# A change to a kernel

A Trainium2 kernel in raw Bass. Each change is traced through the code before it is run; then its result is given, and at the end why.

## The inputs

From the reference program:

~~~python
D_MODEL = 1024
BATCH = 1
SEQ = 128
DEPTH = 2
DEC_BATCH = 1
DEC_SEQ = 512
PAST_LEN = 128
GRID_W = 64
RET_HEADS = 4
RET_DK = 128
RET_DV = 256
RET_QK_W = RET_HEADS * RET_DK
RET_V_W = RET_HEADS * RET_DV
RET_CHUNK = 128
NA_HEADS = 8
NA_DH = 64
NA_W = NA_HEADS * NA_DH
NA_WIN_H = 8
NA_WIN_W = 16
Q_BLOCK = 128
D_FF = -(-8 * D_MODEL // (3 * 256)) * 256
ROPE_BASE = 10000.0
EPS = 1e-6
IN_WIDTHS = (RET_QK_W, RET_QK_W, RET_V_W, RET_V_W, NA_W, NA_W, NA_W)
IN_WIDTH = sum(IN_WIDTHS)
kernel_name = 'hybrid_retention_natten_diffusion_step'
_drawn_inputs = setup_inputs
def setup_inputs(seed: int = 0) -> dict:
    key = jax.random.key(seed)
    ks = jax.random.split(key, 24)
    f32 = jnp.float32
    nrm = lambda k, shape, s: jax.random.normal(k, shape, f32) * s
    gamma0 = 1.0 - 2.0 ** (-5.0 - np.arange(RET_HEADS, dtype=np.float32))
    logit0 = jnp.asarray(np.log(gamma0 / (1.0 - gamma0)), f32)
    return {
        'x_prompt': nrm(ks[0], (BATCH, SEQ, D_MODEL), 1.0),
        'x_sample': nrm(ks[1], (DEC_BATCH, DEC_SEQ, D_MODEL), 1.0),
        'cache_na_k': nrm(ks[2], (DEC_BATCH, DEPTH, PAST_LEN, NA_HEADS, NA_DH), 1.0),
        'cache_na_v': nrm(ks[3], (DEC_BATCH, DEPTH, PAST_LEN, NA_HEADS, NA_DH), 1.0),
        'state_ret': nrm(ks[4], (DEC_BATCH, DEPTH, 2, RET_HEADS, RET_DK, RET_DV), 0.5),
        'c': nrm(ks[5], (DEC_BATCH, D_MODEL), 1.0),
        'c_ctx': nrm(ks[6], (D_MODEL,), 1.0),
        'w_ada': nrm(ks[7], (DEPTH, D_MODEL, 6 * D_MODEL), 0.5 * D_MODEL ** -0.5),
        'b_ada': nrm(ks[8], (DEPTH, 6 * D_MODEL), 0.01),
        'norm_pre_mix': 1.0 + nrm(ks[9], (DEPTH, D_MODEL), 0.05),
        'norm_post_mix': 1.0 + nrm(ks[10], (DEPTH, D_MODEL), 0.05),
        'norm_pre_ffn': 1.0 + nrm(ks[11], (DEPTH, D_MODEL), 0.05),
        'norm_post_ffn': 1.0 + nrm(ks[12], (DEPTH, D_MODEL), 0.05),
        'w_in': nrm(ks[13], (DEPTH, D_MODEL, IN_WIDTH), D_MODEL ** -0.5),
        'ret_decay_logit': logit0[None, None, :] + nrm(ks[14], (DEPTH, 2, RET_HEADS), 0.1),
        'ret_gn_gain': 1.0 + nrm(ks[15], (DEPTH, RET_V_W), 0.05),
        'na_rpb': nrm(ks[16], (DEPTH, NA_HEADS, 2 * NA_WIN_H - 1, 2 * NA_WIN_W - 1), 0.02),
        'w_ret_out': nrm(ks[17], (DEPTH, RET_V_W, D_MODEL), RET_V_W ** -0.5),
        'w_na_out': nrm(ks[18], (DEPTH, NA_W, D_MODEL), NA_W ** -0.5),
        'w_gate': nrm(ks[19], (DEPTH, D_MODEL, 2 * D_MODEL), D_MODEL ** -0.5),
        'w_o': nrm(ks[20], (DEPTH, D_MODEL, D_MODEL), D_MODEL ** -0.5),
        'w_ffn_gate': nrm(ks[21], (DEPTH, D_MODEL, D_FF), D_MODEL ** -0.5),
        'w_ffn_up': nrm(ks[22], (DEPTH, D_MODEL, D_FF), D_MODEL ** -0.5),
        'w_ffn_down': nrm(ks[23], (DEPTH, D_FF, D_MODEL), D_FF ** -0.5),
    }
def setup_inputs(seed=0):
    import zlib
    import numpy as np
    out = dict(_drawn_inputs(seed))
    spreads = {}
    factors = {'norm_post_ffn': 2.787, 'na_rpb': 45.981}
    for name, (base, spread) in spreads.items():
        noise = np.random.default_rng([zlib.crc32(name.encode()), seed]).standard_normal(out[name].shape)
        drawn = base * np.exp(spread * noise) if base else spread * noise
        out[name] = __import__('jax').numpy.asarray(drawn.astype(out[name].dtype))
    for name, factor in factors.items():
        out[name] = (out[name] * factor).astype(out[name].dtype)
    return out
~~~

## The kernel

This version passes the check below. Parts that the changes do not touch are left out, as marked.

~~~python
from contextlib import ExitStack
import numpy as np
import concourse.bass as bass
from concourse import mybir
P = 128
D = 1024
KD = D // P
NS, NP_ = 512, 128
T = NS + NP_
HALF = T // 2
DEPTH = 2
RH, DV = 4, 256
# ... lines 13 to 15 left out
DFF = 2816
FB = DFF // 256
# ... lines 18 to 21 left out
TILES = T // P
# ... lines 23 to 27 left out
SEVEN, SIX = 2, 6
# ... lines 29 to 53 left out
        self.step, self.count = step, 0
    def add(self, n=1):
        self.count += n * self.step
    def value(self, more=0):
        return self.count + more * self.step
class Units(Tally):
# ... lines 60 to 70 left out
    def get(self):
        self.eng.wait_ge(self.ready, self.count + 1)
        return self.tile()
    def release(self, instruction):
        instruction.then_inc(self.free[self.count % 2], 1)
        self.add()
    def wait_released(self, back):
        self.eng.wait_ge(self.free[(self.count - back) % 2], (self.count - back) // 2 + 1)
def build(nc, x_in, w_main, w_first, w_ada, params, decay, state_in, ctx_k, ctx_v, biases, ccol, cvec,
# ... lines 80 to 82 left out
    with ctx:
# ... lines 84 to 96 left out
        hmh = fixed("hmh", [P, KD, T], F32R)
        hml = fixed("hml", [P, KD, T], F32R)
# ... lines 99 to 128 left out
        Z = top[0]
# ... lines 130 to 138 left out
        B = KD * T * 4
        merged = at("merged", [P, KD, T], Z)
        mix = at("mix", [P, TILES, D], Z)
# ... lines 142 to 221 left out
        hidh = f0("hidh", [P, 2, 2, T], F32R); hidl = f0("hidl", [P, 2, 2, T], F32R)
# ... lines 223 to 225 left out
        hmh_w, hml_w = (at(f"{n}_w", [P, KD, T], i * B) for i, n in enumerate(("hmh", "hml")))
        twhole = [at(f"t{i + 1}w", [P, 4, HALF], tm.p + (2 * i + 1) * 4 * HALF * 4) for i in range(2)] + [None] +                 [at("t4w", [P, 4, HALF], csb_at + 4 * HALF * 4)]
        tsum = [[tm(f"t1{n}", [P, 4, HALF], F32R)[:, :, :] for n in "hl"], [tm(f"t2{n}", [P, 4, HALF], F32R)[:, :, :] for n in "hl"],
                [m[:, 0:4, HALF:T] for m in (hmh, hml)],
                [at(f"t4{n}", [P, 4, HALF], csb_at + i * 4 * HALF * 4, F32R)[:, :, :] for i, n in enumerate("hl")]]
        whole_sums = [twhole[0][:, :, :], twhole[1][:, :, :], hml_w[:, 0:4, HALF:T], twhole[3][:, :, :]]
# ... lines 232 to 239 left out
        sigs = [sig, pm("sig1", [P, T])]
# ... lines 241 to 254 left out
        ss_ready, rt_ready, rr_ready, xn_ready, xs_ready = sems("ss_ready rt_ready rr_ready xn_ready xs_ready")
        tr_ready, tr_free, hmh_ready, hm_ready, z_ready, zh_ready, hm0_ready = sems("tr_ready tr_free hmh_ready hm_ready z_ready zh_ready hm0_ready")
        wo_done, gm_ready, rows_out, gains_in = sems("wo_done gm_ready rows_out gains_in")
        yv_ready, ysd_ready, yn_scaled, x_saved, x_back = sems("yv_ready ysd_ready yn_scaled x_saved x_back")
# ... lines 259 to 271 left out
        hid_hi, hid_ready = sems("hid_hi hid_ready")
        seven_done, seven_copied, seven_added, seven_gate, seven_up = sems("seven_done seven_copied seven_added seven_gate seven_up")
        ws_full, ws_hi, ws_ready, ts_full, ts_hi, ts_ready = sems("ws_full ws_hi ws_ready ts_full ts_hi ts_ready")
        block = ctx.enter_context(nc.Block())
        def f32(ap):
            return ap.bitcast(F32)
        def halves(ap):
            return ap.rearrange("p (a b) -> p a b", a=2)
        def flat(ap):
            return ap.rearrange("p a b -> p (a b)")
# ... lines 282 to 303 left out
        AV_HALF = [(slice(256, 512), slice(0, 256)), (slice(0, 384), slice(256, T))]
# ... lines 305 to 324 left out
        def _(pe):
# ... lines 326 to 344 left out
            def slab(cols):
# ... lines 346 to 348 left out
                hi, lo = (t[slot[i]][:, :].rearrange("p (k n) -> p k n", n=cols) for t in (wh, wl))
# ... lines 350 to 352 left out
            def column(wait_chunk=None):
                w, _, _ = slab(P)
                linear(w, (hmh, hml), KD, wait_chunk)
                slab_over()
            def values():
                parts = [slab(256)[1:] for _ in range(2)]
                for tiles in (range(4), range(4, 5)):
                    u = U.take()
                    for t in tiles:
                        out = u[:, t % 4 // 2, t % 2 * 256:t % 2 * 256 + 256]
                        for k in range(KD):
                            a = [m[:, k, t * P:(t + 1) * P] for m in (hmh, hml)]
                            hi, lo = parts[k // 4]
# ... lines 366 to 368 left out
            def turn_tile():
# ... lines 370 to 375 left out
                of = xu[:, i, :] if i < TILES else xs[i % 2][:, :]
# ... lines 377 to 436 left out
            for l in range(DEPTH):
# ... lines 438 to 626 left out
                def mixer_part(u, t, ks):
                    cols = slice(t * P, (t + 1) * P)
                    for k in ks:
# ... lines 630 to 632 left out
                        hi, lo = parts[k]
# ... lines 634 to 655 left out
                def down_tile(u, b, t, weights, first, last):
                    for n in range(2):
                        hi, lo = weights[n]
# ... lines 659 to 662 left out
                def down(b):
                    pe.wait_ge(hid_ready, downs.value(1) * 2)
# ... lines 665 to 670 left out
                def seven(r):
# ... lines 672 to 686 left out
                    pe.wait_ge(ts_ready, 2)
# ... lines 688 to 697 left out
                    pe.wait_ge(ts_ready, 4)
# ... lines 699 to 705 left out
                def gate_up(b):
                    if l < DEPTH - 1 or b < SEVEN:
                        for _ in range(4):
                            column()
                    else:
                        for n in range(2):
                            seven((b - SEVEN) * 2 + n)
# ... lines 713 to 715 left out
                for b in range(1, FB - 1):
                    gate_up(b)
                    down(b - 1)
                gate_up(FB - 1)
                pe.wait_ge(hid_ready, downs.value(1) * 2)
                weights = [slab(512)[1:] for _ in range(2)]
                units = []
                for t in range(2):
                    units.append(U.take())
                    U.add()
                    down_tile(units[t], FB - 2, t, weights, True, False)
                pe.wait_ge(hid_ready, downs.value(2) * 2)
                last_weights = [slab(512)[1:] for _ in range(2)]
                for t in range(2):
                    down_tile(units[t], FB - 1, t, last_weights, False, True).then_inc(unit_ready, 1)
                for t in range(2, TILES):
                    u = U.take()
                    down_tile(u, FB - 2, t, weights, True, False)
                    if l < DEPTH - 1:
                        turn_tile()
                    U.give(down_tile(u, FB - 1, t, last_weights, False, True))
# ... lines 737 to 759 left out
        def _(g):
            g.memset(epsc[:, :], EPS).then_inc(const_set, 1)
            g.dma_start(x[:, :, :], x_in).then_inc(x_back, 16)
            for to, of in ((lt[:, 5, :], decay), (ident[:, :], ident_in), (par[:, :, :], params), (zpos[:, :], zpos_in)):
                g.dma_start(to, of).then_inc(early_in, 16)
            g.wait_ge(first_in[KD - 1], 16)
            for to, of in ((rel[:, :], rel_in), (pos[:, :, :], pos_in), (rope[:, :, :], rope_in)):
                g.dma_start(to, of).then_inc(const_in, 16)
# ... lines 768 to 775 left out
            for l in range(DEPTH):
                if l:
                    g.wait_ge(hm_ready, 4 * l * TILES)
                    g.dma_start(x_keep, x[:, :, :]).then_inc(x_saved, 16)
# ... lines 780 to 811 left out
                if l == 0:
                    g.wait_ge(gm_ready, 1)
                    for n, of in enumerate((gm1, gm2)):
                        for i in range(2):
                            g.dma_start(g_rows[0, n, i].rearrange("(c p) -> p c", p=P), of[:, 0, :, i], allow_slow_non_contiguous=True).then_inc(rows_out, 16)
                    g.wait_ge(rows_out, 64)
                g.wait_ge(merged_ready, l * 2 * KD + 2 * KD)
                gains_on_all(0)
                if l:
                    g.wait_ge(x_saved, l * 16)
# ... lines 822 to 831 stand in the diff
                    modulation(ADA)
                    g.wait_ge(ada_done, DEPTH * ADA - 2 * KD)
                gains_on_all(1)
                if l == DEPTH - 1:
                    g.wait_ge(seven_done, 7 * (last_gate + 1) + 3)
                    g.dma_start(x[:, :, :], x_keep).then_inc(x_back, 16)
                if l == 0:
                    g.wait_ge(gm_ready, 2)
                    for n, of in enumerate((gm1, gm2)):
                        for i in range(2):
                            g.dma_start(g_rows[1, n, i].rearrange("(c p) -> p c", p=P), of[:, 1, :, i], allow_slow_non_contiguous=True).then_inc(rows_out, 16)
                    g.wait_ge(rows_out, 128)
            for t in range(TILES):
                g.wait_ge(xn_ready, 3 * TILES + t + 1)
# ... lines 846 to 852 left out
        def _(act):
            U = Units(act, unit, unit_ready, unit_free)
            slabs, heads, lins, squares, tiles, hids = (Tally() for _ in range(6))
            def split(n=1):
                for _ in range(n):
                    i = slabs.count
                    if i < SLABS:
                        act.wait_ge(w_in[slot[i]], turn_of[i] * 16)
                        act.activation(wh[slot[i]][:, :], raw[slot[i]][:, :], ACT.Copy).then_inc(w_hi[slot[i]], 1)
                        slabs.add()
            def hi_of_unit(out, view, scale=1.0):
                act.activation(out, view, ACT.Copy, scale=scale).then_inc(unit_hi, 1)
            def root(of, spare, ss, rt, t):
                act.activation(spare, of, ACT.Square, accum_out=ss[:, t:t + 1]).then_inc(ss_ready, 1)
# ... lines 867 to 869 left out
            def modulated(t, scale, shift):
# ... lines 871 to 882 left out
                act.activation(hmh[:, 0:4, t * P:(t + 1) * P], zs[:, 0:4, :], ACT.Copy).then_inc(hmh_ready, 1)
                if by_two(i):
                    act.wait_ge(zv_ready, halves_of(i))
                act.activation(hmh[:, 4:8, t * P:(t + 1) * P], zs[:, 4:8, :], ACT.Copy).then_inc(hmh_ready, 1)
# ... lines 887 to 910 left out
            for c in range(KD):
                act.wait_ge(z_ready, c + 1)
                act.activation(hmh[:, c, :], xt[:, c, :], ACT.Copy).then_inc(zh_ready, 1)
            split(2)
            act.wait_ge(const_in, CONSTS)
            for l in range(DEPTH):
                for h in range(RH):
# ... lines 918 to 929 left out
                    for n, (to, sw, scale) in enumerate(((qs, qsw, 1.0), (ks, ksw, K_SCALE))):
                        u = U.get()
                        for of, part in whole(u, to[:, :], l and h == 0):
                            a = act.activation(part, of, ACT.Copy, scale=scale)
                        U.release(a)
                        if l or h or n:
                            split()
                        act.drain()
# ... lines 938 to 941 left out
                    for n, (to, of) in enumerate(((qh, qs), (kh, ks))):
                        act.wait_ge(roped, heads.count * 2 + n + 1)
                        act.activation(to[:, :], of[:, :], ACT.Copy).then_inc(qk_hi, 1)
# ... lines 945 to 960 left out
                    act.drain()
# ... lines 962 to 994 left out
                for j in range(2):
# ... lines 996 to 1007 left out
                    act.drain()
# ... lines 1009 to 1019 left out
                for to, scale in ((nqk[0][0], -Q_SCALE), (nqk[0][2], 1.0)):
                    u = U.get()
                    if scale == 1.0:
                        keys_of_context(l * NPAIR, u[:, 1, 192:HALF])
                    hi_of_unit(halves(to[:, :]), u[:, :, 0:HALF], scale)
                    U.add()
                    split(1 if scale != 1.0 else 2)
                for n in range(2):
                    ps = slice(n * 2, n * 2 + 2)
                    u = U.get()
# ... lines 1030 to 1034 left out
                    u = U.get()
# ... lines 1036 to 1049 left out
                def half_column(p, h):
                    view = lin[:, lins.count % 2, 0:HALF]
                    act.wait_ge(lin_ready, lins.count + 1)
                    if p == NPAIR - 1:
                        act.activation(gate4[:, h // 2, h % 2 * HALF:(h % 2 + 1) * HALF], view, ACT.Copy).then_inc(lin_free[lins.count % 2], 1)
                    else:
                        if h == 3:
                            keys_of_context(l * NPAIR + p + 1, view[:, 192:HALF])
                        act.activation(nqk[(p + 1) % 2][h // 2 * 2][:, h % 2 * HALF:(h % 2 + 1) * HALF], view, ACT.Copy,
# ... lines 1059 to 1068 left out
                for i in range(STEPS + 3):
# ... lines 1070 to 1085 left out
                    for q, half in sums_at(i):
                        of, cols = AV_HALF[half]
                        for hh in range(2):
# ... lines 1089 to 1092 left out
                            act.activation(avs[there, cols], av[here, hh, of], ACT.Copy).then_inc(av_half, 1)
# ... lines 1094 to 1106 left out
                for J in range(2):
                    for n in range(2 if J == 0 else 0, 4):
                        u = U.get()
                        U.release(act.activation(halves(gate4[:, n, :]), u[:, :, 0:HALF], ACT.Sigmoid))
# ... lines 1111 to 1121 left out
                for t in range(TILES + 1):
                    if t == TILES - 1:
                        split(3)
                    if t < TILES:
                        u = U.get()
                        root(u[:, :, :], halves(t1[t % 2][:, :]), ss1, rt1, t)
                        U.add()
                    if t >= 1:
                        modulated(t - 1, am2[:, l], mod[:, l, SH2:SH2 + KD])
                    if t < TILES:
# ... lines 1132 to 1137 stand in the diff
                        act.wait_ge(hid_ready, hids.count)
# ... lines 1139 to 1151 stand in the diff
                        act.wait_ge(w_in[slot[i]], turn_of[i] * 16)
                        act.activation(wh[slot[i]][:, :], raw[slot[i]][:, :], ACT.Copy).then_inc(w_hi[slot[i]], 1)
                    elif part == 1:
                        act.wait_ge(ws_full, r + 1)
                        act.activation(wh[slot[i + 1]][:, :], raw[slot[i + 1]][:, :], ACT.Copy).then_inc(w_hi[slot[i + 1]], 1)
                    else:
                        act.activation(wsum[r % 2][0][:, :, :], wwhole[r % 2][:, :, :], ACT.Copy).then_inc(ws_hi, 1)
                        slabs.add(2)
# ... lines 1160 to 1164 left out
                def seven_block(b):
                    r = (b - SEVEN) * 2
                    pair_high(r + 1, 0)
                    seven_copy(r)
                    for part in (1, 2):
                        pair_high(r + 1, part)
                    split(2)
                    for n in range(2):
                        act.wait_ge(seven_added, 7 * r + 7)
# ... lines 1174 to 1180 stand in the diff
                        act.wait_ge(seven_up, r + n + 1)
                        act.activation(hidh[:, b % 2, n, :], sigs[n][:, :], ACT.Copy).then_inc(hid_hi, 1)
# ... lines 1183 to 1210 stand in the diff
                        U.add()
                        U.wait_released(1)
                        if l == 0 and t >= 2:
                            act.wait_ge(tr_ready, tiles.count)
                        root(mix[:, t, :], xs[(tiles.count + min(t, 1)) % 2][:, :], ss1, rt1, t)
                    if l == 0 and t >= 1:
                        modulated(t - 1, am1[:, 1], mod[:, 1, SH1:SH1 + KD])
                    if l == 0 and t < TILES:
                        act.wait_ge(xn_ready, TILES + t + 1)
                        root(x[:, t, :], mix[:, t, :], ss2, rt2, t)
# ... lines 1221 to 1223 left out
        def _(dve):
            U = Units(dve, unit, unit_ready, unit_free)
            slabs, heads, lins, roots, hids, tiles, tiles_z, his, adas, layer, lows, merges = (Tally() for _ in range(12))
            def split(n=1):
                for _ in range(n):
                    i = slabs.count
                    if i < SLABS:
                        dve.wait_ge(w_hi[slot[i]], turn_of[i])
                        dve.tensor_tensor(wl[slot[i]][:, :], raw[slot[i]][:, :], f32(wh[slot[i]][:, :]), ALU.subtract)\
                           .then_inc(w_lo[slot[i]], 1)
                        slabs.add()
            def low_of_merged(c):
                merges.add()
                dve.wait_ge(m_hi, merges.count)
                lo(ml[:, c, :], merged[:, c, :], mh[:, c, :]).then_inc(m_ready, 1)
            def lo(out, full, hi):
                return dve.tensor_tensor(out, full, f32(hi), ALU.subtract)
# ... lines 1241 to 1248 left out
            def residual(of, to, t):
                inverse(rr1, rt1, t)
                a = dve.scalar_tensor_tensor(out=to, in0=of, scalar=rr1[:, t:t + 1], in1=gains[:, 1 if t == TILES - 1 else 0, :],
                                             op0=ALU.mult, op1=ALU.mult)
                return a
            def add_residual(of, t):
                dve.drain()
                dve.tensor_tensor(x[:, t, :], x[:, t, :], of, ALU.add).then_inc(xn_ready, 1)
# ... lines 1257 to 1264 left out
            def modulated(t, scale, shift):
# ... lines 1266 to 1276 left out
                for half in (slice(0, 4), slice(4, 8)):
                    lows.add()
                    dve.wait_ge(hmh_ready, lows.count)
                    lo(hml[:, half, t * P:(t + 1) * P], zs[:, half, :], hmh[:, half, t * P:(t + 1) * P]).then_inc(hm_ready, 1)
                tiles_z.add()
            def decays():
                dve.tensor_scalar(lt[:, 2, :], lt[:, 5, :], -1.0, None, ALU.mult)
                dve.drain()
# ... lines 1285 to 1287 left out
                dve.drain()
                dve.reciprocal(lt[:, 2, :], lt[:, 2, :])
                dve.drain()
                dve.tensor_tensor(lt[:, 2, :], lt[:, 0, :], lt[:, 2, :], ALU.mult)
                dve.drain()
                dve.tensor_tensor(lt[:, 3, :], lt[:, 2, :], lt[:, 2, :], ALU.mult)
                dve.drain()
                dve.tensor_scalar(lt[:, 4, :], lt[:, 3, :], 1.0 / 15, None, ALU.mult)
                for n in (13, 11, 9, 7, 5, 3):
                    dve.drain()
                    dve.scalar_tensor_tensor(out=lt[:, 4, :], in0=lt[:, 4, :], scalar=1.0 / n, in1=lt[:, 3, :], op0=ALU.add, op1=ALU.mult)
                dve.drain()
                dve.scalar_tensor_tensor(out=lt[:, 4, :], in0=lt[:, 4, :], scalar=1.0, in1=lt[:, 2, :], op0=ALU.add, op1=ALU.mult)
                dve.tensor_scalar(lt[:, 5, :], lt[:, 5, :], 0.0, None, ALU.min)
                dve.drain()
                dve.scalar_tensor_tensor(out=lg[:, :], in0=lt[:, 4, :], scalar=-2.0, in1=lt[:, 5, :], op0=ALU.mult, op1=ALU.add)
                dve.drain()
                dve.tensor_scalar(nlg[:, :], lg[:, :], -1.0, None, ALU.mult)
                dve.drain()
            def modulation(n):
                for _ in range(n):
# ... lines 1309 to 1312 left out
                    for which in range(2):
                        dve.drain()
# ... lines 1315 to 1319 left out
            def scales(l, parts):
                dve.drain()
                for out, part, gain, plus in parts:
                    a = dve.scalar_tensor_tensor(out=out[:, l], in0=mod[:, l, part:part + KD, :], scalar=plus,
# ... lines 1324 to 1326 left out
                dve.drain()
# ... lines 1328 to 1332 left out
            def head_stats():
# ... lines 1334 to 1337 left out
                dve.drain()
# ... lines 1339 to 1341 left out
            def head_scaled():
                dve.wait_ge(ysd_ready, heads.count)
                dve.reciprocal(y_rs[:, :], y_sd[:, :])
                dve.drain()
# ... lines 1346 to 1348 left out
            def head_norm(h):
                u = U.get()
                if h == 0 and layer.count:
                    dve.wait_ge(x_saved, layer.count * 16)
# ... lines 1353 to 1372 left out
            for half in range(2):
                of = slice(half * KD, half * KD + KD)
# ... lines 1375 to 1378 left out
            for c in range(KD + 1):
# ... lines 1380 to 1384 left out
                if c >= 1:
                    dve.wait_ge(zh_ready, c)
                    lo(hml[:, c - 1, :], xt[:, c - 1, :], hmh[:, c - 1, :]).then_inc(hm0_ready, 1)
            split(2)
            dve.wait_ge(const_in, CONSTS)
            for l in range(DEPTH):
                for h in range(RH):
                    at_f, at_b = (l * 2 * RH + d * RH + h for d in range(2))
                    dve.tensor_scalar(dst[:, :], rel[:, :], nlg[:, at_b:at_b + 1], None, ALU.mult)
                    dve.drain()
# ... lines 1395 to 1403 left out
                    for n, (a, b) in enumerate(((qs, qsw), (ks, ksw))):
# ... lines 1405 to 1412 left out
                        dve.drain()
                        dve.tensor_tensor(a[:, 0:NS], a[:, 0:NS], b[:, :], ALU.add).then_inc(roped, 1)
                    for n, (to, of, hi) in enumerate(((ql, qs, qh), (kl, ks, kh))):
                        dve.wait_ge(qk_hi, heads.count * 2 + n + 1)
                        lo(to[:, :], of[:, :], hi[:, :]).then_inc(qk_ready, 1)
# ... lines 1418 to 1421 left out
                    lo(qdl[:, 1, :], ksw[:, :], qdh[:, 1, :]).then_inc(qd_ready, 1)
# ... lines 1423 to 1431 left out
                    lo(s0l[:, :, :], s0r[:, :, :], s0h[:, :, :]).then_inc(s0_ready, 1)
# ... lines 1433 to 1438 left out
                    def p_lo(n):
# ... lines 1440 to 1442 left out
                        lo(pl[:, i * NS:i * NS + w], pst[:, n % 2, 0:w], ph[:, i * NS:i * NS + w]).then_inc(p_ready, 1)
# ... lines 1444 to 1446 left out
                    lo(kzl[:, :, :], kz[:, :, :], kzh[:, :, :]).then_inc(kz_ready, 1)
                    p_lo(0)
                    p_lo(1)
                    dve.drain()
# ... lines 1451 to 1455 left out
                    dve.drain()
# ... lines 1457 to 1461 left out
                def low_parts(of):
                    for c in of:
                        dve.wait_ge(yr_hi, l * KD + c + 1)
                        lo(yrl[:, c, :], yret[:, c, :], yrh[:, c, :]).then_inc(yr_ready, 1)
# ... lines 1466 to 1486 left out
                dve.drain()
                dve.memset(flag[:, :], 0.0).then_inc(merged_ready, KD)
                for to, hi, scale in ((nqk[0][1], nqk[0][0], -Q_SCALE), (nqk[0][3], nqk[0][2], 1.0)):
                    u = U.get()
                    wait_hi()
                    U.release(dve.scalar_tensor_tensor(out=halves(to[:, :]), in0=u[:, :, 0:HALF], scalar=scale,
                                                       in1=f32(halves(hi[:, :])), op0=ALU.mult, op1=ALU.subtract))
                    split(1 if scale != 1.0 else 2)
                for n in range(2):
                    ps = slice(n * 2, n * 2 + 2)
                    wait_hi()
                    u = U.get()
                    for a in range(2):
                        for b in range(2):
                            a_ = lo(nv[:, 2 * a:2 * a + 2, ps, LO[b], :], heads_of(u[:, a, :])[:, :, :, b, :],
                                    nv[:, 2 * a:2 * a + 2, ps, HI[b], :])
                    U.release(a_)
                    wait_hi()
                    u = U.get()
                    U.release(lo(nv[:, 4, ps, 1:3, :], heads_of(u[:, 0, 0:256])[:, 0], nv[:, 4, ps, 0::3, :]))
                    if n == 0:
                        split(2)
                        dve.wait_ge(cv_hi, l + 1)
                        lo(cvl, heads_of(cvr[:, :], 4)[:, 0], cvh).then_inc(cv_ready, 1)
                        dve.wait_ge(ck_hi, l + 1)
                        lo(ckl[:, :, :], ckr[:, :, :], ckh[:, :, :]).then_inc(ck_ready, 1)
                lin, av = U.tile(), U.tile(1)
                dve.drain()
                def half_column(p, h):
                    if p < NPAIR - 1:
                        hi, to = (nqk[(p + 1) % 2][h // 2 * 2 + i][:, h % 2 * HALF:(h % 2 + 1) * HALF] for i in range(2))
                        dve.wait_ge(lin_hi, l * 12 + p * 4 + h + 1)
                        dve.scalar_tensor_tensor(out=to, in0=lin[:, lins.count % 2, 0:HALF], scalar=-Q_SCALE if h < 2 else 1.0,
                                                 in1=f32(hi), op0=ALU.mult, op1=ALU.subtract).then_inc(lin_free[lins.count % 2], 1)
                    lins.add()
                def turned_low(i, hh):
# ... lines 1523 to 1526 left out
                    lo(to, tp[hh][:, 0:n], hi).then_inc(pt_ready, 1)
# ... lines 1528 to 1533 left out
                for i in range(STEPS + 3):
# ... lines 1535 to 1555 left out
                    for q, half in sums_at(i):
                        of, cols = AV_HALF[half]
                        for hh in range(2):
                            rows = slice(64 * hh, 64 * hh + 64)
                            dve.wait_ge(av_half, (l * NPAIR + q) * 4 + half * 2 + hh + 1)
                            dve.tensor_tensor(yna[rows, q, cols], av[rows, hh, of], avs[rows, cols], ALU.add).then_inc(av_free, 1)
                    if i in SPLIT_AT:
                        split()
                for c in range(NPAIR):
                    dve.wait_ge(yn_hi, l * NPAIR + c + 1)
                    lo(ynl[:, c, :], yna[:, c, :], ynh[:, c, :]).then_inc(yn_ready, 1)
# ... lines 1567 to 1569 left out
                for J in range(2):
# ... lines 1571 to 1577 left out
                    for c in range(4):
                        dve.drain()
                        u = U.get()
                        U.wait_released(min(c + 2, 4) if J == 0 else 4)
                        U.release(dve.tensor_tensor(halves(mtmp[:, :]), u[:, :, 0:HALF], halves(gate4[:, c, :]), ALU.mult))
                        dve.drain()
# ... lines 1584 to 1597 left out
                for t in range(TILES + 1):
                    if t == TILES - 1:
                        split(3)
                    if t < TILES:
                        u = U.get()
                        dve.wait_ge(gains_in, (2 * l + 1) * 16)
                        U.release(residual(flat(u[:, :, :]), t1[t % 2][:, :], t))
                        dve.wait_ge(x_back, (l + 2) * 16)
                        add_residual(t1[t % 2][:, :], t)
                    if t >= 1:
                        modulated(t - 1, am2[:, l], mod[:, l, SH2:SH2 + KD])
# ... lines 1609 to 1618 stand in the diff
                        U.wait_released(1)
                        for part, to in whole(u, sig[:, :], b == 0 and n == 0):
                            a = dve.tensor_tensor(to, part, to, ALU.mult)
                        U.release(a)
                        hids.add()
# ... lines 1624 to 1629 stand in the diff
                    if r >= 2:
                        dve.wait_ge(seven_done, 7 * (r - 1))
                    for n in range(2):
                        dve.wait_ge(w_in[slot[i + n]], turn_of[i + n] * 16)
                    (a11, a12), (a21, a22) = ([raw[slot[i + n]][:, h * 512:h * 512 + 512] for h in range(2)] for n in range(2))
                    s1, s2_, s4 = (wwhole[r % 2][:, n, :] for n in range(3))
                    dve.tensor_tensor(s1, a21, a22, ALU.add)
                    dve.tensor_tensor(a21, a11, a21, ALU.subtract)
                    dve.drain()
                    dve.tensor_tensor(s2_, s1, a11, ALU.subtract)
                    dve.drain()
                    dve.tensor_tensor(s4, a12, s2_, ALU.subtract).then_inc(ws_full, 1)
                def pair_low(r, part):
                    i = slabs.count
                    if part < 2:
                        dve.wait_ge(ws_full, r + 1)
                        j = slot[i + part]
                        dve.wait_ge(w_hi[j], turn_of[i + part])
                        lo(wl[j][:, :], raw[j][:, :], wh[j][:, :]).then_inc(w_lo[j], 1)
                    else:
                        dve.wait_ge(ws_hi, r + 1)
                        hi, low = wsum[r % 2]
                        lo(low[:, :, :], wwhole[r % 2][:, :, :], hi[:, :, :]).then_inc(ws_ready, 1)
                        slabs.add(2)
                def seven_add(r, n, a, out, after=None):
                    dve.wait_ge(seven_done, 7 * r + n + 1)
# ... lines 1656 to 1661 stand in the diff
                        pair_low(r + 1, part)
                    for g, (i, to) in enumerate(((r, sigs), (r + 1, (usum[:, 0:T], usum[:, T:])))):
                        dve.wait_ge(seven_copied, i + 1)
                        seven_add(i, 1, c1[i % 2], u2[:, :], 0)
# ... lines 1666 to 1724 stand in the diff
                    if l < DEPTH - 1 or b < SEVEN:
# ... lines 1726 to 1737 stand in the diff
                        break
                    for t in range(TILES):
                        u = U.get()
                        if b == 1:
# ... lines 1742 to 1758 stand in the diff
                    if t < TILES:
                        u = U.get()
                        U.release(dve.tensor_tensor(mix[:, t, :], flat(u[:, :, :]), mix[:, t, :], ALU.add))
                        dve.drain()
                        dve.tensor_tensor(csb[:, t % 2, :], mix[:, t, :], gains[:, 1 if t == TILES - 1 else 0, :], ALU.mult)
                        inverse(rr1, rt1, t)
                        dve.scalar_tensor_tensor(out=x[:, t, :], in0=csb[:, t % 2, :], scalar=rr1[:, t:t + 1], in1=x[:, t, :],
                                                 op0=ALU.mult, op1=ALU.add).then_inc(xn_ready, 1)
# ... lines 1767 to 1778 left out
def main_slabs(last, w_in, w_gate, w_ret_out, w_na_out, w_o, w_fg, w_fu, w_fd):
# ... lines 1780 to 1796 left out
    gate_up = [np.concatenate([slabs_of(w[:, b * 256:(b + 1) * 256], P)[[i]] for i in range(2) for w in (w_fg, w_fu)]) for b in range(FB)]
    if last:
        for b in range(SEVEN, FB):
            gate_up[b] = gate_up[b][[0, 2, 1, 3]]
    down = [slabs_of(w_fd[b * 256:(b + 1) * 256], 512, 2) for b in range(FB)]
    parts.append(gate_up[0])
    for b in range(1, FB - 1):
        parts += [gate_up[b], down[b - 1]]
    parts += [gate_up[FB - 1], down[FB - 2], down[FB - 1]]
# ... lines 1806 to 1833 left out
def kernel(**inputs):
# ... lines 1835 to 1863 left out
    args.append(nc.dram_tensor("x_keep", (P, TILES, D), F32, kind="Internal").ap())
# ... lines 1865 to 1873 left out
~~~

## The check

Each version is built for the chip and then run in the instruction-level simulator with its race detector on. The run must end, and the outputs must be finite and agree with the reference within bounds. A version can fail by a data race, a semaphore race, a deadlock, NaN or inf, wrong values, a read of memory that it has not written, or a refusal by the build. The simulator fills memory that was never written with NaN and refuses most reads of bytes that still belong to an earlier tile.

## Change 1, to the kernel above

~~~diff
--- before.py
+++ after.py
@@ -822,10 +822,13 @@
                 last_slab = l * PER_LAYER + W_O + KD - 1
                 g.wait_ge(w_in[slot[last_slab]], turn_of[last_slab] * 16)
                 g.dma_start(x[:, :, :], x_keep if l else x_in).then_inc(x_back, 16)
+                if l == DEPTH - 1:
+                    for t in range(TILES):
+                        g.wait_ge(xn_ready, 2 * l * TILES + t + 1)
+                        g.dma_start(x_keep[:, t, :], x[:, t, :]).then_inc(x_saved, 16)
+                    g.wait_ge(x_saved, l * 16 + TILES * 16)
                 g.wait_ge(hm_ready, (2 * l + 1) * 2 * TILES)
                 if l == DEPTH - 1:
-                    g.dma_start(x_keep, x[:, :, :]).then_inc(x_saved, 16)
-                    g.wait_ge(x_saved, (l + 1) * 16)
                     last_gate = (FB - SEVEN) * 2 - 2
                     g.wait_ge(seven_done, 7 * (last_gate + 1))
                 if l == 0:
@@ -1132,6 +1135,10 @@
                         act.wait_ge(xn_ready, 2 * l * TILES + t + 1)
                         root(x[:, t, :], t1[t % 2][:, :], ss2, rt2, t)
                 split()
+                def token_sums(of):
+                    for n in of:
+                        act.wait_ge(ts_full, (0, 1, 3, 2)[n] + 1)
+                        act.activation(tsum[n][0], whole_sums[n], ACT.Copy).then_inc(ts_hi, 1)
                 def gate_up(b, more=4):
                     for n in range(2):
                         u = U.get()
@@ -1139,13 +1146,20 @@
                         for of, part in whole(u, sig[:, :], b == 0 and n == 0):
                             a = act.activation(part, of, ACT.Silu)
                         U.release(a)
-                        split()
+                        if more == 4:
+                            split()
                         U.add()
                         U.wait_released(1)
                         act.activation(hidh[:, b % 2, n, :], sig[:, :], ACT.Copy).then_inc(hid_hi, 1)
                         hids.add()
                         if more == 4:
                             split()
+                        else:
+                            if n == 0:
+                                token_sums((0, 1))
+                            split()
+                            if n == 0:
+                                token_sums((3,))
                 def pair_high(r, part):
                     i = slabs.count
                     if part == 0:
@@ -1174,7 +1188,9 @@
                         a = act.activation(sigs[n][:, :], sigs[n][:, :], ACT.Silu)
                     a.then_inc(seven_gate, 1)
                     seven_copy(r + 1)
-                    if b < FB - 1:
+                    if b == FB - 1:
+                        split(2)
+                    else:
                         for part in (0, 1):
                             pair_high(r + 2, part)
                     for n in range(2):
@@ -1183,28 +1199,26 @@
                         hids.add()
                     if b < FB - 1:
                         pair_high(r + 2, 2)
-                def token_sums(of):
-                    for n in of:
-                        act.wait_ge(ts_full, (0, 1, 3, 2)[n] + 1)
-                        act.activation(tsum[n][0], whole_sums[n], ACT.Copy).then_inc(ts_hi, 1)
                 gate_up(0)
                 for b in range(1, FB):
-                    if l == DEPTH - 1 and b == 1:
-                        token_sums((0, 1, 3))
                     if l < DEPTH - 1 or b < SEVEN:
                         gate_up(b, 2 if l == DEPTH - 1 and b == SEVEN - 1 else 4)
                     else:
                         seven_block(b)
                     if l == DEPTH - 1 and b == SEVEN - 1:
-                        token_sums((2,))
-                        for part in range(3):
-                            pair_high(0, part)
-                    if b < FB - 1:
+                        pair_high(0, 0)
+                        for t in range(TILES):
+                            u = U.get()
+                            U.release(act.activation(mix[:, t, :], flat(u[:, :, :]), ACT.Copy))
+                            if t == 0:
+                                pair_high(0, 1)
+                                pair_high(0, 2)
+                            if t == 2:
+                                token_sums((2,))
+                    elif b < FB - 1:
                         U.add(TILES)
                         if l < DEPTH - 1:
                             split(2)
-                if l == DEPTH - 1:
-                    split(2)
                 act.activation(flag_a[:, :], epsc[:, :], ACT.Sqrt)
                 for t in range(TILES + 1):
                     if t < TILES:
@@ -1609,10 +1623,44 @@
                     if t < TILES:
                         scaled(t)
                 split()
+                h11, h12, h21, h22 = (f32(hmh[:, k:k + 4, h * HALF:h * HALF + HALF]) for k in (0, 4) for h in range(2))
+                l11, l12, l21, l22 = (f32(hml[:, k:k + 4, h * HALF:h * HALF + HALF]) for k in (0, 4) for h in range(2))
+                def sum_of_tokens(of):
+                    if of == 0:
+                        dve.wait_ge(x_saved, (l + TILES) * 16)
+                    full = whole_sums
+                    for n, steps in ((0, ((h12, h11, ALU.subtract), (l12, None, ALU.add), (l11, None, ALU.subtract))),
+                                     (1, ((h22, full[0], ALU.subtract), (l22, None, ALU.add))),
+                                     (3, ((h21, full[1], ALU.subtract), (l21, None, ALU.add))))[of:of + 1]:
+                        for a, b, op in steps:
+                            if b is None:
+                                dd = dve.tensor_tensor(full[n], full[n], a, op)
+                            else:
+                                dd = dve.tensor_tensor(full[n], a, b, op)
+                            if a is not steps[-1][0]:
+                                dve.drain()
+                        dd.then_inc(ts_full, 1)
+                        dve.drain()
+                def last_sum_of_tokens():
+                    h, l_ = (m[:, 0:4, HALF:T] for m in (hmh_w, hml_w))
+                    dve.tensor_tensor(h, h22, h12, ALU.subtract)
+                    dve.tensor_tensor(l_, l22, l12, ALU.subtract)
+                    dve.drain()
+                    dve.tensor_tensor(l_, h, l_, ALU.add).then_inc(ts_full, 1)
+                def low_of_tokens(of):
+                    for n in of:
+                        dve.wait_ge(ts_hi, (0, 1, 3, 2)[n] + 1)
+                        lo(tsum[n][1], whole_sums[n], tsum[n][0]).then_inc(ts_ready, 1)
                 def gate_up(b, more=4):
                     for n in range(2):
                         U.add()
-                        split()
+                        if more == 4:
+                            split()
+                        elif n == 0:
+                            sum_of_tokens(0)
+                            sum_of_tokens(1)
+                        else:
+                            low_of_tokens((3,))
                         if l == 0:
                             modulation((0, 3)[n] if b == 0 else (2, 1)[n] if b < FB - 1 else 0)
                         u = U.get()
@@ -1624,6 +1672,12 @@
                         dve.wait_ge(hid_hi, hids.count)
                         lo(hidl[:, b % 2, n, :], sig[:, :], hidh[:, b % 2, n, :]).then_inc(hid_ready, 1)
                         if more == 4:
+                            split()
+                        elif n == 0:
+                            split()
+                            sum_of_tokens(2)
+                            low_of_tokens((0, 1))
+                        else:
                             split()
                 def pair_sums(r):
                     i = l * PER_LAYER + 4 + W_O + KD + 6 * (SEVEN - 1) + 6 * (r // 2) + 2 * (r % 2)
@@ -1656,6 +1710,11 @@
                     if after is not None and 7 * r + after:
                         dve.wait_ge(seven_added, 7 * r + after)
                     dve.tensor_tensor(out, place(r, n), a[:, :], ALU.add).then_inc(seven_added, 1)
+                def low_of_hidden(b):
+                    for n in range(2):
+                        hids.add()
+                        dve.wait_ge(hid_hi, hids.count)
+                        lo(hidl[:, b % 2, n, :], sigs[n][:, :], hidh[:, b % 2, n, :]).then_inc(hid_ready, 1)
                 def seven_block(b):
                     r = (b - SEVEN) * 2
                     for part in (0, 1):
@@ -1666,59 +1725,30 @@
                         if g == 0:
                             pair_low(r + 1, 2)
                         seven_add(i, 2, u2, u4[:, :], 1)
+                        if g == 1:
+                            split()
+                        elif b > SEVEN:
+                            low_of_hidden(b - 1)
+                            dve.wait_ge(hid_ready, hids.count)
                         seven_add(i, 3, u4, to[0][:, HALF:T], 2)
+                        if g == 1:
+                            split()
                         seven_add(i, 4, u4, to[1][:, HALF:T])
                         seven_add(i, 4, u2, u3[:, :])
-                        if g == 0:
-                            split()
                         seven_add(i, 5, c1[i % 2], to[0][:, 0:HALF])
-                        if g == 0:
-                            split()
-                        elif b < FB - 1:
+                        if g == 1 and b < FB - 1:
                             pair_sums(r + 2)
+                        elif g == 1:
+                            split(2)
                         seven_add(i, 6, u3, to[1][:, 0:HALF], 5)
                     dve.wait_ge(seven_gate, r // 2 + 1)
                     dve.wait_ge(seven_added, 7 * r + 14)
                     for n in range(2):
                         dve.tensor_tensor(sigs[n][:, :], usum[:, n * T:n * T + T], sigs[n][:, :], ALU.mult).then_inc(seven_up, 1)
-                def low_of_hidden(b):
-                    for n in range(2):
-                        hids.add()
-                        dve.wait_ge(hid_hi, hids.count)
-                        lo(hidl[:, b % 2, n, :], sigs[n][:, :], hidh[:, b % 2, n, :]).then_inc(hid_ready, 1)
-                h11, h12, h21, h22 = (f32(hmh[:, k:k + 4, h * HALF:h * HALF + HALF]) for k in (0, 4) for h in range(2))
-                l11, l12, l21, l22 = (f32(hml[:, k:k + 4, h * HALF:h * HALF + HALF]) for k in (0, 4) for h in range(2))
-                def sums_of_tokens():
-                    dve.wait_ge(x_saved, (l + 1) * 16)
-                    full = whole_sums
-                    for n, steps in ((0, ((h12, h11, ALU.subtract), (l12, None, ALU.add), (l11, None, ALU.subtract))),
-                                     (1, ((h22, full[0], ALU.subtract), (l22, None, ALU.add))),
-                                     (3, ((h21, full[1], ALU.subtract), (l21, None, ALU.add)))):
-                        for a, b, op in steps:
-                            if b is None:
-                                dd = dve.tensor_tensor(full[n], full[n], a, op)
-                            else:
-                                dd = dve.tensor_tensor(full[n], a, b, op)
-                            if a is not steps[-1][0]:
-                                dve.drain()
-                        dd.then_inc(ts_full, 1)
-                        dve.drain()
-                def last_sum_of_tokens():
-                    h, l_ = (m[:, 0:4, HALF:T] for m in (hmh_w, hml_w))
-                    dve.tensor_tensor(h, h22, h12, ALU.subtract)
-                    dve.tensor_tensor(l_, l22, l12, ALU.subtract)
-                    dve.drain()
-                    dve.tensor_tensor(l_, h, l_, ALU.add).then_inc(ts_full, 1)
-                def low_of_tokens(of):
-                    for n in of:
-                        dve.wait_ge(ts_hi, (0, 1, 3, 2)[n] + 1)
-                        lo(tsum[n][1], whole_sums[n], tsum[n][0]).then_inc(ts_ready, 1)
                 gate_up(0)
                 for b in range(1, FB):
                     if l == 0 and b < FB - 1:
                         modulation(2)
-                    if l == DEPTH - 1 and b == 1:
-                        sums_of_tokens()
                     if l == 0 and b == FB - 1:
                         scales_mix(1)
                         scales_ffn(1)
@@ -1726,12 +1756,15 @@
                         gate_up(b, 2 if l == DEPTH - 1 and b == SEVEN - 1 else 4)
                     else:
                         seven_block(b)
-                    if l == DEPTH - 1 and b == 1:
-                        low_of_tokens((0, 1, 3))
                     if l == DEPTH - 1 and b == SEVEN - 1:
+                        pair_sums(0)
                         last_sum_of_tokens()
-                        pair_sums(0)
+                        for part in range(3):
+                            pair_low(0, part)
                         low_of_tokens((2,))
+                        pair_sums(1)
+                        U.add(TILES)
+                        continue
                     if b == FB - 1:
                         if l == DEPTH - 1:
                             low_of_hidden(b)
@@ -1742,17 +1775,14 @@
                             U.release(dve.tensor_copy(mix[:, t, :], flat(u[:, :, :])))
                         else:
                             U.release(dve.tensor_tensor(mix[:, t, :], flat(u[:, :, :]), mix[:, t, :], ALU.add))
-                        if l == DEPTH - 1 and b >= SEVEN - 1:
+                        if l == DEPTH - 1:
                             if t == 3:
                                 pair_sums((b + 1 - SEVEN) * 2 + 1)
-                            if t == 0 and b >= SEVEN:
-                                low_of_hidden(b)
                             if t in (0, 1, 2):
                                 pair_low((b + 1 - SEVEN) * 2, t)
                         elif t in (1, 3):
                             split()
                 if l == DEPTH - 1:
-                    split(2)
                     dve.wait_ge(x_back, (l + 3) * 16)
                 dve.wait_ge(gains_in, (2 * l + 2) * 16)
                 for t in range(TILES + 1):
~~~

### Trace

1. Hunks in order.
 - GpSimd: in the last layer x goes to `x_keep` in five DMAs, each behind `xn_ready`; `x_saved` then reaches 16 + 80.
 - ACT: `token_sums` moves into `gate_up(1, 2)` with shifted splits.
 - ACT `seven_block`: at `b == FB - 1` it gains `split(2)`.
 - ACT main loop: at b = 1 ACT evacuates the five `down(0)` units to `mix`.
 - DVE: `sums_of_tokens` is cut into three parts spread through `gate_up(1, 2)`.
 - DVE: `low_of_hidden(b - 1)` runs inside `seven_block(b)`, the down splits move to g = 1, and the final `split(2)` moves there too.
 - DVE at b = 1: the unit loop is replaced by pair work, `U.add(TILES)` and `continue`.

2. `x_saved` values. Layer 1 saves first (16). The block then adds 5 × 16, giving 96. GpSimd waits `l * 16 + TILES * 16` = 96 and DVE waits `(l + TILES) * 16` = 96. Five DMAs share the semaphore. The Trainium skill's DMA page warns that a partial count does not say which transfer landed, but both waits want the full sum. The wait for 16 in `head_norm` comes before the residuals whose `xn_ready` opens the new DMAs, so it cannot be met by them.

3. Is `x[:, t, :]` final when it is saved? `xn_ready` has 10 from layer 0, and `2 * l * TILES + t + 1` gives 11 to 15, incremented by `add_residual` itself. The earlier read of `x_keep` is complete, because DVE passed `x_back` 48 before those adds. ACT's `root` only reads x. The rewrite of that area begins at `sum_of_tokens(0)`, behind 96. GpSimd needs only DVE for this, and DVE needs `gains_in` from `gains_on_all(0)`, already issued. No cycle.

4. Slab counts. `pair_sums(0)` starts at FFN slab 4 + 6 = 10. Both engines lead by 4, `gate_up(0)` splits 4 more (slabs 4 to 7), and `gate_up(1, 2)` must split 8 and 9. ACT: one `split()` after `hidh` at n = 0 and one at n = 1. DVE: likewise, after each `hidl`. The counts reach 10 on both. The columns of `gate_up(1)` use 4 to 7, split beforehand, so the later position of 8 and 9 starves only `down(0)` for a time.

5. Does the token interleave lock?
 - DVE n = 0: sums 0 and 1 (`ts_full` 1, 2), unit, hidl, split, sum 3 (`ts_full` 3), lows 0 and 1.
 - ACT n = 0: silu, `wait_released`, hidh, `token_sums((0, 1))` wanting 1 and 2, split, `token_sums((3,))` wanting 3.
 - DVE's split needs ACT's split, which precedes the wait for 3. DVE n = 1 then wants `ts_hi` 3, given by ACT before its n = 1 silu. The chain always advances.

6. In-place hazards. `twhole[0]` sits at tm.p + 5120, the same bytes as the low part of t1. `lo` overwrites it, so sum 1 must have read `full[0]` first: it has. Sum 3 reads `full[1]`, and `low_of_tokens((0, 1))` stands after it, with a `dve.drain()` between. ACT's reads precede `ts_hi`, which each low awaits. The sums read h12 and l12 before `last_sum_of_tokens` overwrites them, and PE's columns were finished when DVE got the last `gate_up(1)` unit.

7. b = 1 evacuation. PE `down(0)` waits on slabs 8 and 9, `hid_ready` and unit releases, now ACT's.
 - ACT: `pair_high(0, 0)`, t0, `pair_high(0, 1)` wanting `ws_full` 1, part 2, t1, t2, `token_sums((2,))` wanting `ts_full` 4, t3, t4.
 - DVE: `pair_sums(0)` (`ws_full` 1), last sum (`ts_full` 4), three `pair_low`, low 2 wanting `ts_hi` 4, `pair_sums(1)`.
 - DVE posts both counts before it needs anything from ACT. `pair_sums(1)` may need slots that `down(0)` frees, and that needs ACT alone. The slot map and loader are left out.

8. Does DVE at b = 2 read `mix` before ACT wrote it? `down(1)` tile 0 takes the unit released by ACT's t = 3 copy, and tile 1 the one from t = 4. ACT's `then_inc` on each copy leads through PE's take and `unit_ready` to DVE's `U.get`. `mix[:, 0]` and every later tile is ordered. Counts: ACT adds five by release, DVE five by `U.add(TILES)`. The operands are fp32, PSUM to SBUF on ACT, which is legal. Earlier DVE users of the Z area precede `hid_ready`, on which PE waited.

9. Delayed hidden lows. Blocks 3 to 10 do lows 2 to 9, and the end does 10. PE's `down(b - 1)` wants them only after `gate_up(b)`, while DVE issues them after product index 2 of the same block, so PE needs no hidden value to get there. `sigs` is rewritten first by `seven_add(i, 3, u4, to[0]...)`; the new `dve.wait_ge(hid_ready, hids.count)` makes the low reads complete. ACT's read of `sigs` precedes `hid_hi`. Its next Silu into `sigs` waits for `seven_added`, later still. The `hidl` half was last read by `down(b - 3)`, before units DVE has already consumed.

10. Splits in seven blocks. Normal block: DVE pair r+1 (+2), then two at g = 1, matching ACT's `split(2)`, which ACT issues before its wait for `seven_added`. Last block: slabs k+4, k+5 are `down[9]`, and k+6, k+7 are `down[10]`. Earlier blocks ask for k+6 and k+7 at that very place through `pair_sums(r + 2)` and `pair_high(r + 2, ...)`, before product 6 is added, so no further loading is required. The `seven_added` total stays 7 (indices 1, 2, 3, 4, 4, 5, 6), in the same order.

11. Remaining doubt: `pair_sums(1)` may write `wwhole[1]` one tile sooner than before, and its address is left out. Nothing printed shows an overlap with it. The riskiest new access is ACT's write of `mix` followed by DVE's accumulation, closed by the release on ACT's copy and PE's take. No fault follows from the printed lines, so the check should be passed.

Verdict before the run: it passes the check (chance of passing: 83 in 100).

### Result

The version passed the check. It also gave the right result on a Trainium2 chip.

## Why change 1 passed

A near version deadlocked:

~~~text
DeadlockException: Deadlock detected!
simulate(): machine quiescent with 18 timeline(s) still parked — deadlock:
  core 0 I-13390: parked on SemWait { wait: SyncWait { sync_type: semaphore, id: 121, ant_name: Some("w_lo5"), wait_mode: sem_ge_imm, wait_value: Some(15), wait_reg: None }, receive_overhead_ns: 12 }
  core 0 I-16314: parked on SemWait { wait: SyncWait { sync_type: semaphore, id: 144, ant_name: Some("unit_ready"), wait_mode: sem_ge_imm, wait_value: Some(261), wait_reg: None }, receive_overhead_ns: 0 }
[cut]
~~~

From that version to this one:

~~~diff
--- before.py
+++ after.py
@@ -1156,6 +1156,9 @@
                             split()
                         else:
-                            token_sums(((0, 1), (3,))[n])
+                            if n == 0:
+                                token_sums((0, 1))
                             split()
+                            if n == 0:
+                                token_sums((3,))
                 def pair_high(r, part):
                     i = slabs.count
~~~

The easiest place to break is `gate_up(1, 2)` on ACT and DVE. At n = 1 DVE runs `low_of_tokens((3,))`, which waits for `ts_hi` 3, before its `U.get()` and before it multiplies and releases the up unit. At the same n, ACT must pass `U.wait_released(1)` for that unit before it reaches anything placed after `hids.add()`. The third `ts_hi` must therefore be issued before that wait. Here it does: `if n == 0: token_sums((3,))` stands after ACT's split. DVE's own `split()` then passes, `sum_of_tokens(2)` raises `ts_full` to 3, and ACT answers.

The near version used `token_sums(((0, 1), (3,))[n])`, so the copy for sum 3 came at n = 1, behind `U.wait_released(1)`. ACT waited for DVE's release and DVE waited for ACT's `ts_hi`, for ever. The splits behind that point were never issued, so likely PE is the waiter on `w_lo5` at 15. The message does not name the owner of the `unit_ready` 261 wait, and the cut hides the rest. The rule, that an engine's waits block its later instructions, is read from the code; the message confirms only a quiescent deadlock. The other orderings (`x_saved` at 96, `mix` through release and take) close as well.

The trace in hindsight. The forecast was right. Step 5 decided it: it has DVE's n = 1 wait for `ts_hi` 3 "given by ACT before its n = 1 silu", exactly the order that the near version lacked. It did not name `U.wait_released(1)` as what would close the cycle. The recounts hold: 16 + 80 = 96 for `x_saved`, 11 to 15 for `xn_ready`, ten slabs, and seven `seven_added` increments for each product set. Steps 7, 10 and 11 leaned on left-out slot, loader and address lines; this run shows no deadlock or race there. The chip run gave the right result too.

To carry over. When sums, copies and low parts are spread over the trips of a loop shared by two engines, list for each trip what each engine waits for before it releases the shared unit, and check that each awaited increment is issued ahead of the other engine's wait for that release.
